# A change to a kernel

A Trainium2 kernel in Tile. Each change is traced through the code before it is run; then its result is given, and at the end why.

## The inputs

From the reference program:

~~~python
D_MODEL = 1024
BATCH = 1
SEQ = 512
DEPTH = 2
GRID_W = 64
CTX_LEN = 256
SSD_HEAD_DIM = 64
SSD_INNER = D_MODEL
SSD_HEADS = SSD_INNER // SSD_HEAD_DIM
SSD_GROUPS = 4
SSD_STATE = 128
SSD_GN = SSD_GROUPS * SSD_STATE
SSD_CONV_W = 5
SSD_CONV_DIM = SSD_INNER + 2 * SSD_GN
SSD_CHUNK = 128
NA_HEAD_DIM = 64
NA_WIDTH = D_MODEL // 2
NA_HEADS = NA_WIDTH // NA_HEAD_DIM
NA_WIN_ROWS = 8
NA_WIN_COLS = 16
DIFF_SUB_DIM = 64
DIFF_HEADS = D_MODEL // (2 * DIFF_SUB_DIM)
Q_BLOCK = 128
ROPE_BASE = 10000.0
D_FF = ((8 * D_MODEL // 3 + 255) // 256) * 256
FFN_CONV_W = 3
ALPHA = (2.0 * DEPTH) ** 0.25
BETA = (8.0 * DEPTH) ** -0.25
LN_EPS = 1e-5
RMS_EPS = 1e-5
N_EVEN = (DEPTH + 1) // 2
N_ODD = DEPTH // 2
HYB_SPLITS = [SSD_INNER, SSD_INNER + SSD_CONV_DIM, SSD_INNER + SSD_CONV_DIM + 2 * SSD_HEADS, SSD_INNER + SSD_CONV_DIM + 2 * SSD_HEADS + NA_WIDTH, SSD_INNER + SSD_CONV_DIM + 2 * SSD_HEADS + 2 * NA_WIDTH]
HYB_OUT = SSD_INNER + NA_WIDTH
~~~

The reference program's inputs, by name, type and shape:

~~~text
x: float32 [1, 512, 1024]
c: float32 [1, 1024]
ctx: float32 [1, 256, 1024]
c_ctx: float32 [1024]
ada_w: float32 [2, 1024, 6144]
ada_b: float32 [2, 6144]
ln1_g: float32 [2, 1024]
ln1_b: float32 [2, 1024]
ln2_g: float32 [2, 1024]
ln2_b: float32 [2, 1024]
ffn_w_up: float32 [2, 1024, 5632]
ffn_conv_w: float32 [2, 3, 5632]
ffn_conv_b: float32 [2, 5632]
ffn_w_down: float32 [2, 2816, 1024]
hyb_w_in: float32 [1, 1024, 4640]
ssd_conv_w: float32 [1, 5, 2048]
ssd_conv_b: float32 [1, 2048]
ssd_a_log: float32 [1, 2, 16]
ssd_dt_bias: float32 [1, 2, 16]
ssd_d: float32 [1, 2, 16]
ssd_norm_w: float32 [1, 1024]
na_rpb: float32 [1, 8, 15, 31]
hyb_w_out: float32 [1, 1536, 1024]
diff_w_in: float32 [1, 1024, 3072]
diff_lambda: float32 [1, 4, 64]
diff_subln_w: float32 [1, 128]
diff_w_out: float32 [1, 1024, 1024]
~~~

## The kernel

This version passes the check below. Parts that the changes do not touch are left out, as marked.

~~~python
import math
from contextlib import ExitStack
from itertools import chain
import numpy as np
import concourse.bass as bass
import concourse.tile as tile
from concourse import mybir
F32 = mybir.dt.float32
F32R = mybir.dt.float32r
I32 = mybir.dt.int32
AF = mybir.ActivationFunctionType
OP = mybir.AluOpType
AX = mybir.AxisListType.X
PSUM = bass.MemoryType.PSUM
DRAM = bass.MemoryType.DRAM
RIGHT = "right"
D = 1024
NX = 512
NCX = 256
NT = NX + NCX
KC = 8
GW = 64
D_FF = 2816
NF = D_FF // 128
H = 16
NEG = -1.0e30
ALPHA = (2.0 * 2) ** 0.25
LN_EPS = 1e-5
RMS_EPS = 1e-5
LAM_INIT = 0.8 - 0.6 * math.exp(-0.3 * 1)
CB_CHUNKS = [(0, 64), (64, 128), (192, 128), (320, 128), (448, 64)]
NA_BLOCKS = [((0, 1), 0, 192), ((1, 2), 64, 256), ((2, 3), 192, 256), ((3, 4), 320, 192)]
LOWER = 0
FR = 0.5
FO0 = 0.0
PREP0 = 3
AFFLOW = 0
GATEH = 2
LOP = 0
XY = 0
ORD = "C"
ZORD = (0, 1, 2)
ENG = ("AAAAAAAA", "DDDD", "PDPD")
class Ring:
    def __init__(self, *seq):
        self.seq, self.n = list(seq), 0
    def tile(self, shape, dtype, name, tag):
        pool, tag = self.seq[self.n % len(self.seq)]
        self.n += 1
        return pool.tile(shape, dtype, name=name, tag=tag)
def emit(tc, T, dbg=None):
# ... lines 52 to 55 left out
    def bcast(name, off, n, parts=128):
        t = T[name]
        return bass.AP(tensor=t.tensor, offset=t.offset + off, ap=[[0, parts], [1, n]])
    def dump(name, src):
        if name in dbg:
            nc.sync.dma_start(dbg[name], src)
    cst = enter(tc.tile_pool(name="cst", bufs=1))
    blk = enter(tc.tile_pool(name="blk", bufs=18))
    rawp = enter(tc.tile_pool(name="rawp", bufs=2))
    arp = enter(tc.tile_pool(name="arp", bufs=2))
    wf = enter(tc.tile_pool(name="wf", bufs=8))
    drp = enter(tc.tile_pool(name="drp", bufs=1, space=DRAM))
    pm2 = enter(tc.tile_pool(name="pm2", bufs=2, space=PSUM))
    MM = [(pm2, "mm")] * 2
    pmm = Ring(*MM)
    def load_c(name, shape, eng=None):
        t = cst.tile(shape, F32, name="c_" + name)
        (eng or nc.gpsimd).dma_start(t, T[name])
        return t
    cond0 = load_c("cond", [128, KC, 2], nc.sync)
    cond = cst.tile([128, KC, 32], F32, name="condp")
# ... lines 77 to 79 left out
    adab = load_c("ada_b", [128, 2, 6, KC], nc.scalar)
    Arow = cst.tile([128, 32], F32, name="Arow")
    nc.scalar.dma_start(Arow, bcast("a_log", 0, 32))
    dtb = cst.tile([128, 32], F32, name="dtb")
    nc.scalar.dma_start(dtb, bcast("dt_bias", 0, 32))
    dsk = cst.tile([128, 2, 16], F32, name="dsk")
    nc.scalar.dma_start(dsk.rearrange("p a b -> p (a b)"), bcast("ssd_d", 0, 32))
    ident, trif, trib, ones = (cons[:, i] for i in range(4))
    modT, biased = {}, set()
    scrM = drp.tile([2, 6, 2, 4, 2, 128], F32, name="scrM")
    W = (wf, "w")
    wring = [W]
    wcount = [0]
    def wchunk(src, shape, gate=None, eng=None):
        n = int(np.prod(shape))
        wp, tag = wring[wcount[0] % len(wring)]
        wcount[0] += 1
        hi = wp.tile([128, 1024], F32R, name="whi", tag=tag)
        lo = wp.tile([128, 1024], F32R, name="wlo", tag=tag)
        raw = rawp.tile([128, 1024], F32, name="raw", tag="raw")
# ... lines 100 to 104 left out
        return [t[:, :n].rearrange("p (a b) -> p a b", a=shape[0]) for t in (hi, lo)]
    def wrows(src, n, shape, eng=None):
        m = shape[0] * shape[1]
        return [wchunk(src[:, m * i:m * i + m], shape, None, eng) for i in range(n)]
    def ada_steps(l, w, h, pool, tag):
        ps = pool.tile([128, 512], F32, name="adaps", tag=tag)
        src = T["ada_w"][l].rearrange("(k p) c -> p k c", p=128)
        for k2 in range(0, KC, 2):
            raw = arp.tile([128, 2, 512], F32, name="araw", tag="ar")
            nc.sync.dma_start(raw, src[:, k2:k2 + 2, 1024 * w + 512 * h:1024 * w + 512 * h + 512])
            for i in range(2):
                for j in range(4):
                    nc.tensor.matmul(ps[32 * j:32 * j + 32, 0:128], cond[:, k2 + i, :], raw[:, i, 128 * j:128 * j + 128],
                                     start=(k2 + i == 0), stop=(k2 + i == KC - 1))
            if k2 < KC - 2:
                yield
        AB = raw[:, 0, 0:128]
        nc.scalar.copy(AB, ps[:, 0:128])
        if (l, w) not in modT:
            modT[l, w] = cst.tile([128, 2, KC], F32, name=f"mod{l}{w}")
        m = modT[l, w][:, :, 4 * h:4 * h + 4]
        for j in range(4):
            nc.sync.dma_start(scrM[l, w, h, j], AB[32 * j:32 * j + 2])
        for s in range(2):
            nc.sync.dma_start(m[:, s], scrM[l, w, h, :, s].rearrange("j p -> p j"))
        yield
    def ada(l, w, h):
        for _ in ada_steps(l, w, h, pmm, "mm"):
            pass
    def ada_first(w, q, pool):
        ps = pna.tile([128, 512], F32, name="adaps", tag="na")
        src = T["ada_w"][0].rearrange("(k p) c -> p k c", p=128)
        for k4 in range(0, KC, 4):
            raw = pool.tile([128, 4, 256], F32, name="araw", tag="st")
            nc.sync.dma_start(raw, src[:, k4:k4 + 4, 1024 * w + 256 * q:1024 * w + 256 * q + 256])
            for i in range(4):
                for j in range(4):
                    nc.tensor.matmul(ps[32 * j:32 * j + 32, 0:64], cond[:, k4 + i, :], raw[:, i, 64 * j:64 * j + 64],
                                     start=(k4 + i == 0), stop=(k4 + i == KC - 1))
        AB = raw[:, 0, 0:64]
        nc.scalar.copy(AB, ps[:, 0:64])
        if (0, w) not in modT:
            modT[0, w] = cst.tile([128, 2, KC], F32, name=f"mod0{w}")
        m = modT[0, w][:, :, 2 * q:2 * q + 2]
        nc.tensor.transpose(ps[0:64, 128:256], AB, ident)
        for r in range(2):
            nc.vector.tensor_copy(m[64 * r:64 * r + 64], ps[0:64, 128 + 32 * r:256].rearrange("p (j x) -> p x j", x=32)[:, 0:2, 0::2])
    def modv(l, w):
        t = modT[l, w]
        if (l, w) not in biased:
            biased.add((l, w))
            nc.vector.tensor_tensor(t, t, adab[:, l, w].unsqueeze(1).to_broadcast([128, 2, KC]), op=OP.add)
        return t
    def mod_params(l, which):
        sh, sc = modv(l, 3 * which), modv(l, 3 * which + 1)
        nc.vector.tensor_scalar(sc, sc, 1.0, None, op0=OP.add)
        return sc, sh
    def fold_ln(l, which, sc, sh):
        g, b = lnp[:, l, which, 0, :], lnp[:, l, which, 1, :]
        for s in range(2):
            t = cst.tile([128, KC], F32, name=f"fl{l}{which}{s}")
            nc.vector.tensor_tensor(t, sc[:, s], b, op=OP.mult)
            nc.vector.tensor_tensor(sh[:, s], sh[:, s], t, op=OP.add)
            nc.vector.tensor_tensor(sc[:, s], sc[:, s], g, op=OP.mult)
    def gate_rows(l, which, s, pool, tag, bufs=None):
        w = 3 * which + 2
        t = arp.tile([128, D], F32, name="grow", tag="ar")
        sm = scrM[l, w, :, :, s].rearrange("h j p -> (h j) p")
        nc.sync.dma_start(t.rearrange("p (a b) -> p a b", b=128), sm.unsqueeze(0).to_broadcast([128, 8, 128]))
        G = pool.tile([128, D], F32, name="G", tag=tag, bufs=bufs)
        nc.sync.dma_start(G, bcast("ada_br", (l * 6 + w) * D, D))
        nc.vector.tensor_tensor(G, G, t, op=OP.add)
        nc.scalar.activation(G, G, AF.Copy, scale=1.0 / ALPHA)
        return G
    def rsqrt_(x, pool):
        y = pool.tile([128, x.shape[1]], F32, name="rsy", bufs=4)
        nc.scalar.activation(y, x, AF.Sqrt)
        nc.vector.reciprocal(y, y)
        return y
    def alloc_u():
        ux = [blk.tile([128, 2, 512], F32R, name="ux", tag="b") for _ in range(KC)]
        uc = [blk.tile([128, 2, 2, 256], F32R, name="uc", tag="b") for _ in range(KC // 2)]
        return ux, uc
    def u_pair(u, kp, hl, tt):
        if tt < 4:
            return u[0][2 * kp + hl][:, :, 128 * tt:128 * tt + 128]
        return u[1][kp][:, hl, :, 128 * (tt - 4):128 * (tt - 4) + 128]
    def u_dst(u, kc, hl, tt):
        return u_pair(u, kc // 2, hl, tt)[:, kc % 2]
    def u_x(u, kc, hl):
        return u[0][kc // 2 * 2 + hl][:, kc % 2]
    def u_c(u, kc, hl):
        return u[1][kc // 2][:, hl, kc % 2]
    PASS = ((0, 0), (0, 1), (1, 0))
    def ct_mm(ps, w, rhs):
        n = len(PASS) * KC
        i = 0
        for kc in range(KC):
            for wi, ui in PASS:
                nc.tensor.matmul(ps, w[wi][:, kc], rhs(kc, ui), start=(i == 0), stop=(i == n - 1))
                i += 1
    def ct_x(ps, w, u, parts=1):
        m = NX // parts
        for o in range(0, NX, m):
            ct_mm(ps[:, o:o + m], w, lambda kc, ui: u_x(u, kc, ui)[:, o:o + m])
    def ct_c(ps, w, u):
        ct_mm(ps, w, lambda kc, ui: u_c(u, kc, ui))
    def tc_mm(ps, w, u, tt):
        n = len(PASS) * KC
        i = 0
        for kc in range(KC):
            for wi, ui in PASS:
                nc.tensor.matmul(ps, u_dst(u, kc, ui, tt), w[kc // 4][wi][:, kc % 4], start=(i == 0), stop=(i == n - 1))
                i += 1
    def evac(y, ps, G, hf, tmp, bs, eng):
        t = tmp.tile([128, 512], F32, name="ev", bufs=2)
        nc.vector.tensor_tensor(t, ps, G[:, 512 * hf:512 * hf + 512], op=OP.mult)
        yh = y[:, 512 * hf:512 * hf + 512]
        eng.tensor_tensor(yh, yh, t, op=OP.add)
        if bs is not None:
            nc.vector.bn_stats(bs[:, hf], yh)
    def add_ps(y, ps, hf, bs):
        yh = y[:, 512 * hf:512 * hf + 512]
        nc.vector.tensor_tensor(yh, yh, ps, op=OP.add)
        if bs is not None:
            nc.vector.bn_stats(bs[:, hf], yh)
    def new_stats(tmp):
        return tmp.tile([128, 2, 6], F32, name="bs", bufs=4)
    def mu_rs(bs, tmp):
        mv = tmp.tile([128, 2], F32, name="mv", bufs=4)
        nc.vector.bn_aggr(mv, bs.rearrange("p a b -> p (a b)"))
        ve = tmp.tile([128, 1], F32, name="ve", bufs=4)
        nc.vector.tensor_scalar(ve, mv[:, 1:2], LN_EPS / (ALPHA * ALPHA), None, op0=OP.add)
        return mv[:, 0:1], rsqrt_(ve, tmp)
    def ln_to_u(y, bs, tt, u, sc, sh, tmp, psp, tag, utag="uf", ubufs=2):
        mu, rs = mu_rs(bs, tmp)
        nb = tmp.tile([128, 1], F32, name="nb", bufs=4)
        nc.vector.scalar_tensor_tensor(nb, mu, -1.0, rs, op0=OP.mult, op1=OP.mult)
        s = 0 if tt < 4 else 1
        for kg in range(2):
            ys = y[:, 512 * kg:512 * kg + 512]
            nc.vector.tensor_scalar(ys, ys, mu, rs, op0=OP.subtract, op1=OP.mult)
            tp = psp.tile([128, 4, 128], F32, name="lntp", tag=tag)
# ... lines 248 to 250 left out
            uf = tmp.tile([128, 4, 128], F32, name="uf", tag=utag, bufs=ubufs)
# ... lines 252 to 266 left out
    def affine(y, gb):
        for c in range(0, D, 256):
            for t, op in zip(gb, (OP.mult, OP.add)):
                nc.gpsimd.tensor_tensor(y[:, c:c + 256], y[:, c:c + 256], t[:, c:c + 256], op=op)
    def gb_rows(l, which, pool, tag=None, bufs=None):
        out = []
        for i, nm in enumerate(("ln_g", "ln_b")):
            t = pool.tile([128, D], F32, name=f"gb{i}", tag=tag or f"gb{i}", bufs=bufs)
            nc.gpsimd.dma_start(t, bcast(nm, (l * 2 + which) * D, D))
            out.append(t)
        return out
    s3 = ExitStack()
    pmm.seq = MM + [(s3.enter_context(tc.tile_pool(name="pm3", bufs=1, space=PSUM)), "mm")]
    hyb = ExitStack()
    pss = hyb.enter_context(tc.tile_pool(name="pss", bufs=3, space=PSUM))
    pna = hyb.enter_context(tc.tile_pool(name="pna", bufs=2, space=PSUM))
    rr = cst.tile([128, 6], F32, name="rr")
    u = alloc_u()
    sc0 = cst.tile([128, 2, KC], F32, name="sc00")
    sh0 = cst.tile([128, 2, KC], F32, name="sh00")
    s0 = ExitStack()
    stp = s0.enter_context(tc.tile_pool(name="stp", bufs=20, side=RIGHT))
    def load_u(h):
# ... lines 290 to 296 left out
        for part, n, s in (("xT", 512, 0), ("cT", 256, 1)):
            raw = stp.tile([128, 2, n], F32, name="xraw", tag="st")
# ... lines 299 to 319 left out
    scrY = drp.tile([6, 128, D], F32, name="scrY")
    scrA = drp.tile([4, 128, NT], F32, name="scrA")
    s1 = ExitStack()
    sp = s1.enter_context(tc.tile_pool(name="sp", bufs=1))
    s2 = ExitStack()
    np_ = s2.enter_context(tc.tile_pool(name="np", bufs=1, side=RIGHT))
    sh6 = [128, 6, 32]
    dsum = sp.tile([128, 16], F32, name="dsum")
    dt = sp.tile(sh6, F32, name="dt")
    acs = sp.tile(sh6, F32, name="acs")
    sd = sp.tile(sh6, F32, name="sd")
    wst = sp.tile(sh6, F32, name="wst")
    FO = [4, 5, 0, 1, 2, 3]
    BO = [5, 4, 3, 2, 1, 0]
    cdk = sp.tile([128, 6, 2, 16], F32, name="cdk")
    scr = drp.tile([4, 6, 2, 4, 128], F32, name="scr")
    ssq = sp.tile([128, 6, 4], F32, name="ssq")
    bg = []
    def fill():
        if bg:
            ada(*bg.pop(0))
    dtc = []
    def dt_dense():
        dps = pss.tile([128, 512], F32, name="dps", tag="ax")
        ct_x(dps[0:32], dtw, u)
        dpc = pss.tile([128, 512], F32, name="dpc", tag="ax")
        ct_c(dpc[0:32, 0:256], dtw, u)
        dtc.append(blk.tile([32, NT], F32, name="dtc", tag="b"))
        nc.scalar.copy(dtc[0][:, 0:512], dps[0:32])
        nc.scalar.copy(dtc[0][:, 512:768], dpc[0:32, 0:256])
    def time_steps():
        tp = pss.tile([128, 6, 32], F32, name="dtp", tag="ax")
        for tt in range(6):
            nc.tensor.transpose(tp[:, tt], dtc[0][:, 128 * tt:128 * tt + 128], ident[0:32, 0:32])
        spt = blk.tile([128, 4, 6, 32], F32, name="spt", tag="b")
        v, e, z, z2 = (spt[:, i] for i in range(4))
        a, cd = z, z2
        nc.vector.tensor_tensor(v, tp, dtb.unsqueeze(1).to_broadcast(sh6), op=OP.add)
# ... lines 358 to 372 left out
        cps = pss.tile(sh6, F32, name="cps", tag="ax")
        nc.tensor.matmul(cps[:, :, 0:16], trif, a[:, :, 0:16], start=True, stop=True)
        nc.tensor.matmul(cps[:, :, 16:32], trib, a[:, :, 16:32], start=True, stop=True)
        tps = pss.tile(sh6, F32, name="tps", tag="ax")
# ... lines 377 to 386 left out
        aT = blk.tile([48, NT], F32, name="aT", tag="b")
        for c0, cn in ((0, 4), (4, 2)):
            ap_ = pss.tile([128, 4, 128], F32, name="aps", tag="ax")
# ... lines 390 to 400 left out
        nc.vector.tensor_tensor(dsum, dsk[:, 0], dsk[:, 1], op=OP.add)
    def conv5(ci, src, n, dst):
        nc.scalar.activation(dst, src, AF.Identity, bias=scw[:, ci, 5:6], scale=scw[:, ci, 2:3])
        for tap in (0, 1, 3, 4):
            d = tap - 2
            lo, hi_ = max(0, -d), n - max(0, d)
            nc.vector.scalar_tensor_tensor(dst[:, lo:hi_], src[:, lo + d:hi_ + d], scw[:, ci, tap:tap + 1], dst[:, lo:hi_],
                                           op0=OP.mult, op1=OP.add)
    def xbc_slab(src, cis, tmp, outs):
        pl, tg = (pss, "ax") if cis[0] == 0 else (pmm, "mm")
        pc = pl.tile([128, 2, 256], F32, name="pc", tag=tg)
        for i, ci in enumerate(cis):
            px = pl.tile([128, 512], F32, name="px", tag=tg)
# ... lines 414 to 416 left out
            o = blk.tile([128, NT], F32, name="xt", tag="b") if tmp else sp.tile([128, NT], F32, name="xc", tag="xc", bufs=4)
            if i == 1 and cis != (8, 12):
                fill()
            conv5(ci, px, 512, o[:, 0:512])
            conv5(ci, pc[:, i], 256, o[:, 512:768])
            nc.scalar.activation(o, o, AF.Silu)
            outs.append(o)
            yield
    def dense_ssd(g):
        BC, X = [], []
        yield from xbc_slab(T["w_bc"][g], (8 + g, 12 + g), False, BC)
        yield from xbc_slab(T["w_x"][g], (2 * g, 2 * g + 1), True, X)
        if g == 0:
            time_steps()
        dense[g] = BC, X
        yield
    def dense_z(g):
        w = wrows(T["w_z"][g], 2, (4, 256))
        for t2 in ZORD:
            pz = pmm.tile([128, 2, 256], F32, name="pz", tag="mm")
            zt = sp.tile([128, 2, 256], F32, name="zs", tag="zs", bufs=3)
            for i in range(2):
                tc_mm(pz[:, i], w, u, 2 * t2 + i)
            nc.scalar.activation(zt, pz, AF.Silu)
            for i in range(2):
                zs[g, 2 * t2 + i] = zt[:, i]
            yield
    def x_rows(g):
        BC, X = dense[g]
        xs = []
        for t2 in range(3):
            p = pna.tile([128, 2, 256], F32, name="xtp", tag="na")
            for i in range(2):
                for j in range(2):
                    tt = 2 * t2 + i
                    nc.tensor.transpose(p[:, i, 128 * j:128 * j + 128], X[j][:, 128 * tt:128 * tt + 128], ident)
            xt = sp.tile([128, 2, 256], F32, name="xs", tag="xs", bufs=4)
            nc.scalar.copy(xt, p)
            xs += [xt[:, 0], xt[:, 1]]
            if XY:
                yield
        rows[g] = BC, xs
        yield
    def ssd_group(g, BC, xs):
        Bc, Cc = BC
        hs = slice(4 * g, 4 * g + 4)
        Bt = sp.tile([128, 6, 128], F32, name="Bt", bufs=1)
        for c0, cn in ((0, 4), (4, 2)):
            p = pss.tile([128, 4, 128], F32, name="btp", tag="ax")
# ... lines 466 to 469 left out
        PVb = [blk.tile([128, 2, 2, 4, 64], F32, name="PV", tag="b") for _ in range(3)]
        PV = [PVb[k // 2][:, k % 2] for k in range(5)]
# ... lines 472 to 474 left out
        def scaled(c, w, name, eng):
            xd = sp.tile([128, 2, 4, 64], F32, name=name, tag="f2", bufs=4)
            eng.tensor_tensor(xd, xs[c].rearrange("p (h q) -> p h q", q=64).unsqueeze(1).to_broadcast(b4),
                              w[:, c, :, hs].unsqueeze(3).to_broadcast(b4), op=OP.mult)
            return xd
        xw = {}
        for k in range(5):
            for c in (FO[k], BO[k]):
                if c not in xw:
                    xw[c] = scaled(c, wsg, "xw", nc.gpsimd)
            p = pss.tile([128, 2, 256], F32, name="Sps", tag="ax")
            nc.tensor.matmul(p[:, 0], Bt[:, FO[k]], xw[FO[k]][:, 0].rearrange("p h q -> p (h q)"), start=True, stop=True)
            nc.tensor.matmul(p[:, 1], Bt[:, BO[k]], xw[BO[k]][:, 1].rearrange("p h q -> p (h q)"), start=True, stop=True)
            pv = PV[k].rearrange("p d h q -> p d (h q)")
            if k == 0:
                nc.scalar.copy(pv, p)
            else:
                nc.gpsimd.tensor_tensor(PV[k], PV[k - 1], cdk[:, k, :, hs].unsqueeze(3).to_broadcast(b4), op=OP.mult)
                nc.vector.tensor_tensor(pv, pv, p, op=OP.add)
            yield
        for c in (4, 5, 0, 1, 2, 3):
            E = blk.tile([128, 2, 4, 128], F32, name="E", tag="b")
            base = scr[g, c].rearrange("d h l -> (d h l)")
            nc.gpsimd.dma_start(E.rearrange("p d h l -> p (d h l)"), base.unsqueeze(0).to_broadcast([128, 1024]))
            nc.gpsimd.affine_select(out=E[:, 0], in_=E[:, 0], pattern=[[0, 4], [1, 128]], compare_op=OP.is_ge,
                                    fill=NEG, base=0, channel_multiplier=-1)
            nc.gpsimd.affine_select(out=E[:, 1], in_=E[:, 1], pattern=[[0, 4], [-1, 128]], compare_op=OP.is_ge,
                                    fill=NEG, base=0, channel_multiplier=1)
# ... lines 503 to 506 left out
            M = E[:, 0]
# ... lines 508 to 510 left out
            gp = pss.tile([128, 512], F32, name="gp", tag="ax")
# ... lines 512 to 514 left out
            op_ = pss.tile([128, 2, 256], F32, name="op", tag="ax")
            t1 = sp.tile([128, 2, 4, 64], F32, name="t1", tag="f2", bufs=4)
# ... lines 517 to 523 left out
            xD = sp.tile([128, 4, 64], F32, name="xD", tag="xD", bufs=2)
            nc.gpsimd.tensor_tensor(xD, xs[c].rearrange("p (h q) -> p h q", q=64),
                                    dsum[:, hs].unsqueeze(2).to_broadcast([128, 4, 64]), op=OP.mult)
            for d in ds_:
                nc.gpsimd.tensor_tensor(xD, xD, t1[:, d], op=OP.add)
            dg = gp[:, 128:384].rearrange("p (h q) -> p h q", q=64)
            for h in range(4):
                nc.tensor.matmul(dg[:, h], M[:, h], xs[c][:, 64 * h:64 * h + 64], start=True, stop=True)
            nc.vector.tensor_tensor(xD, xD, dg, op=OP.add)
            yf = xD.rearrange("p h q -> p (h q)")
            nc.vector.tensor_tensor(yf, yf, zs.pop((g, c)), op=OP.mult)
            nc.gpsimd.dma_start(scrY[c, :, 256 * g:256 * g + 256], yf)
            nc.scalar.activation(t1[:, 0].rearrange("p h q -> p (h q)"), yf, AF.Square, accum_out=ssq[:, c, g:g + 1])
            yield
    def cbm(t, o=0):
        return t[:, o:o + 512].rearrange("p (cb r c) -> p r cb c", cb=8, r=8)
    def nat(t):
        return t[:, 0:512].rearrange("p (r cb c) -> p r cb c", cb=8, r=8)
    def dense_na(p):
        q = np_.tile([128, NT], F32, name="q")
        k = np_.tile([128, NT], F32, name="k")
        v = np_.tile([128, NT], F32, name="v")
        for i, (dst, sc_) in enumerate(((q, 0.125), (k, 1.0), (v, 1.0))):
            w = wchunk(T["w_qkv"][p, i], (KC, 128))
            px = pmm.tile([128, 512], F32, name="px", tag="mm")
            ct_x(px, w, u)
            pc = pmm.tile([128, 512], F32, name="pc", tag="mm")
            ct_c(pc[:, 0:256], w, u)
            for r in range(0, 8, 4):
                nc.scalar.activation(cbm(dst)[:, r:r + 4], nat(px)[:, r:r + 4], AF.Copy, scale=sc_)
            nc.scalar.activation(dst[:, 512:768], pc[:, 0:256], AF.Copy, scale=sc_)
            yield
        fill()
        densen[p] = q, k, v
        yield
    toks = CB_CHUNKS + [(512, 128), (640, 128)]
    HALF = (slice(0, 64), slice(64, 128))
    def split_qk(q, k):
        Kh = [np_.tile([128, NT], F32R, name=f"nKh{e}") for e in range(2)]
        Kl = np_.tile([128, NT], F32R, name="nKl")
        Q = [np_.tile([128, NT], F32R, name=f"nQ{e}") for e in range(2)]
        for e in range(2):
            nc.any.tensor_copy(Kh[e][HALF[e]], k[HALF[e]])
            nc.scalar.copy(Q[e][HALF[e]], q[HALF[e]])
            nc.vector.tensor_tensor(Q[e][HALF[1 - e]], q[HALF[e]], Q[e][HALF[e]].bitcast(F32), op=OP.subtract)
            nc.any.tensor_copy(Kh[e][HALF[1 - e]], Kh[e][HALF[e]].bitcast(F32))
            nc.gpsimd.tensor_tensor(Kl[HALF[e]], k[HALF[e]], Kh[e][HALF[e]].bitcast(F32), op=OP.subtract)
        return Q, Kh, Kl
    def na_unit(Q, Kh, Kl, V, qo, segs, chunks, bias, out, pool, tp_, nb):
        n = sum(m for _, m in segs)
        Ss = []
        for e in range(2):
            S = pool[0].tile([128, 512], F32, name="S", tag=pool[1])
            o = 0
            for k0, m in segs:
                nc.tensor.matmul(S[:, o:o + m], Q[e][:, qo:qo + 128], Kh[e][:, k0:k0 + m], start=True, stop=False)
                nc.tensor.matmul(S[:, o:o + m], Q[e][HALF[e], qo:qo + 128], Kl[HALF[e], k0:k0 + m], start=False, stop=True)
                o += m
            if bias is not None:
                m = segs[0][1]
                nc.vector.tensor_tensor(S[:, 0:m], S[:, 0:m], bias[:, e, 256 - m:256], op=OP.add)
            P = tp_.tile([128, 512], F32, name="P", bufs=nb)
            nm = tp_.tile([128, 2], F32, name="nm", bufs=2 * nb)
            nc.vector.tensor_reduce(nm[:, 0:1], S[:, 0:n], axis=AX, op=OP.max, negate=True)
            nc.scalar.activation(P[:, 0:n], S[:, 0:n], AF.Exp, bias=nm[:, 0:1], accum_out=nm[:, 1:2])
            nc.vector.reciprocal(nm[:, 1:2], nm[:, 1:2])
            nc.vector.tensor_scalar(P[:, 0:n], P[:, 0:n], nm[:, 1:2], None, op0=OP.mult)
            PT = S.rearrange("p (c q) -> p c q", q=128)
            o = 0
            for i, c in enumerate(chunks):
                m = toks[c][1]
                nc.tensor.transpose(PT[0:m, i], P[:, o:o + m], ident)
                o += m
            Pt = tp_.tile([128, 4, 128], F32, name="Pt", bufs=nb)
            i = 0
            while i < len(chunks):
                m = toks[chunks[i]][1]
                j = i
                while j < len(chunks) and toks[chunks[j]][1] == m:
                    j += 1
                nc.any.tensor_copy(Pt[0:m, i:j], PT[0:m, i:j])
                i = j
            Ss.append((S, Pt))
        av = Ss[0][0][:, 0:128]
        for e in range(2):
            hp = HALF[e]
            for i, c in enumerate(chunks):
                m = toks[c][1]
                nc.tensor.matmul(av[hp], V[0:m, c, hp], Ss[e][1][0:m, i], start=(i == 0), stop=(i == len(chunks) - 1))
        out(av)
    def na_pair(p, q, k, v, pools, tp_=None, nb=2):
        tp_ = tp_ or np_
        QK = split_qk(q, k)
        V = np_.tile([128, 7, 128], F32, name="V")
        for grp in ((1, 2, 3, 5), (6, 0, 4)):
            tp = pna.tile([128, 4, 128], F32, name="vtp", tag="na")
# ... lines 620 to 626 left out
        def out(o, av):
            at_ = np_.tile([128, 128], F32, name="att", bufs=2)
            nc.scalar.copy(at_, av)
            nc.sync.dma_start(scrA[p, :, o:o + 128], at_)
        for b in range(4):
            chunks, k0, nl = NA_BLOCKS[b]
            bt = tp_.tile([128, 2, 256], F32, name="bt", bufs=nb // 2)
            nc.sync.dma_start(bt, T["na_bias"][p, b])
            na_unit(*QK, V, 128 * b, [(k0, nl), (512, 256)], chunks + (5, 6), bt,
                    lambda av: out(128 * b, av),
                    pools[b % len(pools)], tp_, nb)
            yield
        for t in range(2):
            na_unit(*QK, V, 512 + 128 * t, [(512, 256)], (5, 6), None,
                    lambda av: out(512 + 128 * t, av), pools[t % len(pools)], tp_, nb)
            yield
    def run(gens, filler=(), lower=LOWER):
        filler = iter(filler)
        gens = list(gens)
        i = 0
        while gens:
            for g in list(gens):
                if next(g, g) is g:
                    gens.remove(g)
            i += 1
            p = tc.cur_priority
            tc.cur_priority = p + lower
            if int(i * FR + FO0) > int((i - 1) * FR + FO0):
                next(filler, None)
            tc.cur_priority = p
        for _ in filler:
            pass
    dt_dense()
    PNA = (pna, "na")
    dense, densen, rows, zs = {}, {}, {}, {}
    bg[:] = [(0, w, h) for w in (2, 4, 3, 5) for h in range(2)]
    for _ in chain(*([dense_ssd(0), x_rows(0)] if ORD == "A" else [dense_ssd(0), dense_z(0), x_rows(0)])):
        pass
    for g in range(4):
        gens = [ssd_group(g, *rows[g])]
        if g > 0:
            gens.append(na_pair(g - 1, *densen[g - 1], [PNA]))
        fl = []
        for o in {"A": "zdxn", "B": "dnxz", "C": "dxnz", "D": "dznx", "E":"dzxn", "F": "dnzx"}[ORD]:
            if o == "z" and (ORD == "A" or g < 3):
                fl.append(dense_z(g if ORD == "A" else g + 1))
            if o == "n":
                fl.append(dense_na(g))
            if o in "dx" and g < 3:
                fl.append((dense_ssd if o == "d" else x_rows)(g + 1))
        run(gens, chain(*fl))
    N = densen[3]
    while bg:
        fill()
    ssr = sp.tile([128, 6], F32, name="ssr")
    nc.vector.tensor_reduce(ssr, ssq, axis=AX, op=OP.add)
# ... lines 683 to 686 left out
    op4 = s4.enter_context(tc.tile_pool(name="op4", bufs=1))
    s5 = ExitStack()
    np2 = s5.enter_context(tc.tile_pool(name="np2", bufs=1))
    nw = op4.tile([128, D], F32, name="nw")
# ... lines 691 to 693 left out
    G = [gate_rows(0, 0, s, op4, f"G{s}") for s in range(2)]
    acts, atts, Yt = {}, {}, {}
    def prep_y(tt):
        yr = arp.tile([128, D], F32, name="yr", tag="ar")
        nc.sync.dma_start(yr, scrY[tt])
        nc.vector.scalar_tensor_tensor(yr, yr, rr[:, tt:tt + 1], nw, op0=OP.mult, op1=OP.mult)
        acts[tt] = [blk.tile([128, KC, 128], F32R, name=f"act{i}", tag="b") for i in range(2)]
        for kg in range(2):
            tp = pss.tile([128, 4, 128], F32, name="ytp", tag="ax")
            for q in range(4):
                nc.tensor.transpose(tp[:, q], yr[:, 512 * kg + 128 * q:512 * kg + 128 * q + 128], ident)
            ks = slice(4 * kg, 4 * kg + 4)
            nc.scalar.copy(acts[tt][0][:, ks], tp)
            nc.vector.tensor_tensor(acts[tt][1][:, ks], tp, acts[tt][0][:, ks].bitcast(F32), op=OP.subtract)
    def prep_att(p):
        ar_ = op5.tile([128, NT], F32, name="ar", bufs=2)
        nc.sync.dma_start(ar_, scrA[p])
        atts[p] = [op5.tile([128, NT], F32R, name=f"att{p}{i}") for i in range(2)]
        hi, lo = atts[p]
        for r in range(0, 8, 4):
            hr, ar = nat(hi)[:, r:r + 4], cbm(ar_)[:, r:r + 4]
            nc.scalar.copy(hr, ar)
            nc.vector.tensor_tensor(nat(lo)[:, r:r + 4], ar, hr.bitcast(F32), op=OP.subtract)
        nc.scalar.copy(hi[:, 512:768], ar_[:, 512:768])
        nc.vector.tensor_tensor(lo[:, 512:768], ar_[:, 512:768], hi[:, 512:768].bitcast(F32), op=OP.subtract)
    def load_res(tt):
        Yt[tt] = blk.tile([128, D], F32, name="y", tag="b")
        nc.sync.dma_start(Yt[tt], T["x_tc"][128 * tt:128 * tt + 128])
    def out_y():
        for hf in range(2):
            w = [wchunk(T["w_out"][hf, s], (2, 512)) for s in range(3)]
            for tt in range(6):
                ps = pmm.tile([128, 512], F32, name="po", tag="mm")
                m = 0
                for kt in range(6):
                    for wi, ui in PASS:
                        nc.tensor.matmul(ps, acts[tt][ui][:, kt], w[kt // 2][wi][:, kt % 2], start=(m == 0), stop=(m == 17))
                        m += 1
                evac(Yt[tt], ps, G[0 if tt < 4 else 1], hf, op4, None, nc.gpsimd)
                yield
    def out_att():
# ... lines 735 to 737 left out
        for tt in range(6):
            bs = new_stats(op4)
            for hf in range(2):
                ps = pmm.tile([128, 512], F32, name="po", tag="mm")
# ... lines 742 to 757 left out
    op5 = s2.enter_context(tc.tile_pool(name="op5", bufs=1, side=RIGHT))
    wx2 = s2.enter_context(tc.tile_pool(name="wx2", bufs=4, side=RIGHT))
# ... lines 760 to 768 left out
    six = enter(tc.tile_pool(name="six", bufs=2, side=RIGHT))
    def ffn(l, u, Y, with_ctx, u_next, last, close, pieces=()):
        n = NT if with_ctx else NX
        sR = ExitStack()
        fR = sR.enter_context(tc.tile_pool(name=f"fR{l}", bufs=1, side=RIGHT))
        acts = {}
        fcw = fR.tile([128, 2 * NF, 4], F32, name="fcw")
        nc.sync.dma_start(fcw, T["fcw"][:, l])
        def conv3(ci, src, m, dst):
            f = fcw[:, ci]
            nc.scalar.activation(dst, src, AF.Identity, bias=f[:, 3:4], scale=f[:, 1:2])
            for tap in (0, 2):
                d = tap - 1
                lo, hi_ = max(0, -d), m - max(0, d)
                nc.vector.scalar_tensor_tensor(dst[:, lo:hi_], src[:, lo + d:hi_ + d], f[:, tap:tap + 1], dst[:, lo:hi_],
                                               op0=OP.mult, op1=OP.add)
        def up(j, parts):
            hv = []
            if with_ctx:
                pc = pmm.tile([128, 2, 256], F32, name="fpc", tag="mm")
            for i in range(2):
                w = wchunk(T["w_up"][l, j, i], (KC, 128))
                px = pmm.tile([128, 512], F32, name="fpx", tag="mm")
                ct_x(px, w, u, parts)
                o = fR.tile([128, n], F32, name=f"cv{i}", tag=f"cv{i}", bufs=2)
                conv3(j + NF * i, px, 512, o[:, 0:512])
                hv.append(o)
                if with_ctx:
                    ct_c(pc[:, i], w, u)
                    conv3(j + NF * i, pc[:, i], 256, o[:, 512:768])
            val, gt = hv
            nc.scalar.activation(gt, gt, AF.Silu)
            nc.vector.tensor_tensor(val, val, gt, op=OP.mult)
            if not with_ctx or j % 6 < 4:
                at_ = fR.tile([128, 2, n], F32R, name="fact", bufs=4 if with_ctx else 6)
            else:
                at_ = six.tile([128, 2, n], F32R, name="fact", tag="six")
            nc.scalar.copy(at_[:, 0], val)
            nc.gpsimd.tensor_tensor(at_[:, 1], val, at_[:, 0].bitcast(F32), op=OP.subtract)
            acts[j] = at_
        def down(gs):
# ... lines 810 to 813 left out
            for tt in range(n // 128):
                bs = new_stats(fL) if tail else None
                for hf in range(2):
                    ps = pd.tile([128, 512], F32, name="pdn", tag="ax")
# ... lines 818 to 845 left out
        NG = NF // 2
        up(0, 2)
        up(1, 2)
        close()
        sL = ExitStack()
        fL = sL.enter_context(tc.tile_pool(name=f"fL{l}", bufs=1))
        if last:
            pmm.seq = MM + [(sL.enter_context(tc.tile_pool(name="pm3", bufs=1, space=PSUM)), "mm")]
        pd = sL.enter_context(tc.tile_pool(name=f"pd{l}", bufs=3, space=PSUM))
        pt = sL.enter_context(tc.tile_pool(name=f"pt{l}", bufs=2, space=PSUM))
        G = [gate_rows(l, 1, s, fL, f"G{s}") for s in range(2 if with_ctx else 1)]
        steps = (x for p in pieces for x in ada_steps(*p, pt, "lt"))
        def bgstep(n):
            for _ in range(n):
                next(steps, None)
        if not pieces:
            wring[:] = [W, W, W, W, (arp, "ar")]
        for gi in range(1, NG):
            up(2 * gi, 2 if gi < 2 else 1)
# ... lines 865 to 878 left out
    def close_hyb():
        s4.close()
        hyb.close()
# ... lines 882 to 884 left out
    def d_v(hp):
        w = wrows(T["w_dv"][hp], 2, (4, 256), nc.gpsimd if hp == 0 and LOP else None)
        V = six.tile([128, 6, 256], F32, name="dV", tag="six")
        for tt in range(6):
            pv = pmm.tile([128, 512], F32, name="pv", tag="mm")
            tc_mm(pv[:, 0:256], w, u, tt)
            nc.scalar.copy(V[:, tt], pv[:, 0:256])
            yield V
    def take(gen, n):
        for _ in range(n):
            v = next(gen)
        return v
    V = take(d_v(0), 6)
    sL.close()
    sR.close()
    pmm.seq = MM
    s3.close()
    s6 = ExitStack()
    pax = s6.enter_context(tc.tile_pool(name="dax", bufs=2, space=PSUM))
    pS = s6.enter_context(tc.tile_pool(name="dS", bufs=2, space=PSUM))
    s7 = ExitStack()
    dp = s7.enter_context(tc.tile_pool(name="dp", bufs=1))
    rope = dp.tile([128, 2, NX], F32, name="rope")
    nc.sync.dma_start(rope, T["rope"])
    lamt = dp.tile([128, 4, 64], F32, name="lamt", tag="qraw", bufs=2)
    nc.sync.dma_start(lamt.rearrange("p a b -> p (a b)"), bcast("lam", 0, 256))
    lp = dp.tile([128, 2, 64], F32, name="lp", tag="dsq", bufs=2)
    ls = dp.tile([128, 2], F32, name="ls")
    nlam = dp.tile([128, 1], F32, name="nlam")
# ... lines 914 to 919 left out
    dss = dp.tile([128, 8, 4], F32, name="dss")
    ds0 = dp.tile([128, 8, 4], F32, name="ds0")
    rso = dp.tile([128, 8, 4], F32, name="rso")
    def rot(px, scale, r):
        raw = dp.tile([128, NX], F32, name="qraw", tag="qraw", bufs=2)
        nc.scalar.activation(raw, px, AF.Copy, scale=scale)
        sw = dp.tile([128, NX], F32, name="qsw", tag="qsw", bufs=1)
        for b in range(4):
            s = b ^ 1
            nc.scalar.dma_start(sw[32 * b:32 * b + 32], raw[32 * s:32 * s + 32])
        nc.vector.tensor_tensor(r, raw, rope[:, 0], op=OP.mult)
        nc.gpsimd.tensor_tensor(sw, sw, rope[:, 1], op=OP.mult)
        nc.vector.tensor_tensor(r, r, sw, op=OP.add)
    def d_qk(h):
        w = wchunk(T["w_dqk"][h, 1], (KC, 128))
        pk = pmm.tile([128, 512], F32, name="pk", tag="mm")
        ct_x(pk, w, u, 2 if h < 2 else 1)
        rk = dp.tile([128, NT], F32, name="rk", bufs=1)
        rot(pk, 1.0, rk[:, 0:NX])
        pc = pmm.tile([128, 512], F32, name="dpc", tag="mm")
# ... lines 940 to 942 left out
        pq = pmm.tile([128, 512], F32, name="pq", tag="mm")
        ct_x(pq, w, u, 2 if h < 2 else 1)
        Kh = [dp.tile([128, NT], F32R, name=f"Kh{e}", bufs=2) for e in range(2)]
        Kl = dp.tile([128, NT], F32R, name="Kl", bufs=2)
# ... lines 947 to 950 left out
        rq = dp.tile([128, NX], F32, name="rq", tag="rq", bufs=1)
        rot(pq, 0.125, rq)
        Q = [dp.tile([128, NX], F32R, name=f"Q{e}", bufs=2) for e in range(2)]
# ... lines 954 to 957 left out
    def d_head(h, Q, Kh, Kl, V, filler=()):
        filler = iter(filler)
        ob = dp.tile([128, 4, 128], F32, name="ob", bufs=3)
        for tt in range(4):
            ts = slice(128 * tt, 128 * tt + 128)
            Ss = [pS.tile([128, 1024], F32, name="dSp", tag="S") for e in range(2)]
# ... lines 964 to 971 left out
            sums = (ds0[:, h, tt:tt + 1], dp.tile([128, 1], F32, name="ds1", bufs=4))
            for e in range(2):
                nm = dp.tile([128, 1], F32, name="dnm", bufs=6)
                nc.vector.tensor_reduce(nm, Ss[e][:, 0:768], axis=AX, op=OP.max, negate=True)
                P = dp.tile([128, NT], F32, name="dP", bufs=4)
# ... lines 977 to 982 left out
            At = dp.tile([128, 6, 128], F32, name="At", bufs=2)
            for c0, cn in ((0, 4), (4, 2)):
                tp = pax.tile([128, 4, 128], F32, name="atp", tag="ax")
# ... lines 986 to 988 left out
            o = pax.tile([128, 512], F32, name="avp", tag="ax")
            for c in range(6):
                nc.tensor.matmul(o[:, 0:128], At[:, c], V[:, c, 128 * (h % 2):128 * (h % 2) + 128], start=(c == 0), stop=(c == 5))
            sq = dp.tile([128, 128], F32, name="dsq", tag="dsq", bufs=2)
# ... lines 993 to 995 left out
        for _ in filler:
# ... lines 997 to 1000 left out
    def d_prep(h, obs=None):
# ... lines 1002 to 1010 left out
        for i in range(2):
            if obs:
                ob = obs[i]
            else:
                ob = (blk if h else dp).tile([128, 4, 128], F32, name="ob", tag="b" if h else "ob", bufs=None if h else 3)
                nc.sync.dma_start(ob, scrO[h + i])
            nc.vector.tensor_tensor(ob, ob, rso[:, h + i].unsqueeze(2).to_broadcast([128, 4, 128]), op=OP.mult)
            at_ = blk.tile([128, 2, 512], F32R, name="dact", tag="b")
            tp = (pax if h == 6 else pmm).tile([128, 512], F32, name="otp", tag="ax" if h == 6 else "mm")
# ... lines 1020 to 1025 left out
    def d_out(hs, acts, wr=W, last=False):
# ... lines 1027 to 1030 left out
        for tt in range(4):
            bs = new_stats(dp) if last else None
            for hf in range(2):
                ps = pmm.tile([128, 512], F32, name="dpo", tag="mm")
# ... lines 1035 to 1044 left out
    scrO = drp.tile([8, 128, 4, 128], F32, name="scrO")
    qn = d_qk(0)
    if GATEH < 0:
        G = gate_rows(1, 0, 0, arp, "ar")
    obs = []
    filler, acts = (), []
    for h in range(8):
# ... lines 1052 to 1063 left out
        if h % 2 == 1:
            V = Vn
        if h == GATEH:
            G = gate_rows(1, 0, 0, arp, "ar")
# ... lines 1068 to 1079 left out
    u5 = ([blk.tile([128, 2, 512], F32R, name="u5", tag="b") for k in range(KC)], None)
    for _ in d_out((4, 5, 6, 7), acts + d_prep(6, obs), W, True):
# ... lines 1082 to 1086 left out
    pmm.seq = MM + [(pax, "ax")] * 2
# ... lines 1088 to 1091 left out
def _tiles(w, cols):
    k = w.shape[0] // 128
    return w[:, cols].reshape(k, 128, len(cols)).transpose(1, 0, 2)
def _consts():
    p = np.arange(128)
    s, l = p[:, None], p[None, :]
    c = np.zeros((128, 4, 128), np.float32)
    c[:, 0] = s == l
    c[:, 1] = s <= l
    c[:, 2] = s >= l
    c[:, 3] = 1.0
    return c
def _rope():
    t = np.arange(NX)
    inv = np.float32(10000.0) ** (-np.arange(16, dtype=np.float32) / np.float32(16))
    row = (t // GW).astype(np.float32)
    col = (t % GW).astype(np.float32)
    ang = np.concatenate([row[:, None] * inv, col[:, None] * inv], axis=-1)
    cos, sin = np.cos(ang).T, np.sin(ang).T
    r = np.zeros((128, 2, NX), np.float32)
    for b in range(4):
        r[32 * b:32 * b + 32, 0] = cos
        r[32 * b:32 * b + 32, 1] = -sin if b % 2 == 0 else sin
    return r
# ... lines 1116 to 1119 left out
        _, k0, nl = NA_BLOCKS[b]
# ... lines 1121 to 1131 left out
def prep(inp):
    f = {k: np.asarray(v) for k, v in inp.items()}
    A = {}
# ... lines 1135 to 1160 left out
    ar = np.arange
# ... lines 1162 to 1173 left out
    FLAT = {"w_z": 1, "w_x": 2, "w_bc": 2, "w_qkv": 2, "w_out": 2, "w_up": 3, "w_dqk": 2, "w_dv": 1}
# ... lines 1175 to 1178 left out
def kernel(**inputs):
# ... lines 1180 to 1183 left out
    T = {}
    for k, a in arrays.items():
        T[k] = nc.dram_tensor("in_" + k, a.shape, mybir.dt.from_np(a.dtype), kind="ExternalInput").ap()
    T["out"] = nc.dram_tensor("out_0", (NX, D), F32, kind="ExternalOutput").ap()
# ... lines 1188 to 1192 left out
~~~

## The check

Each version is built for the chip and then run in the instruction-level simulator with its race detector on. The run must end, and the outputs must be finite and agree with the reference within bounds. A version can fail by a data race, a semaphore race, a deadlock, NaN or inf, wrong values, a read of memory that it has not written, or a refusal by the build. The simulator fills memory that was never written with NaN and refuses most reads of bytes that still belong to an earlier tile. Tile gives a tile its slot at its first write; tiles of one tag take their slots in the order in which the code first writes them, while other ready work may be reordered; a deadlock over slots is found when the kernel is built. The race detector takes semaphore waits and drains, with what follows from them, as order. Queue order serves between TensorE's matmuls and transposes, except in the row-tile case below; on another engine it does not order a compute instruction's write after an earlier compute instruction's read, whatever the distance. It also counts as data races, when nothing orders them, two engines on one PSUM bank and 32-partition quadrant, reads included; two matmuls from different row tiles of one tiling mode into one bank and quadrant; and two Pool instructions in which different Q7 cores both read or both write the same 16 partitions, the cores being counted from each operand's start partition. A wait on an engine's compute instruction covers its earlier compute instructions. Most reads of SBUF or PSUM bytes last written under another tensor's name are refused, padding included.

## Change 1, to the kernel above

~~~diff
--- before.py
+++ after.py
@@ -127,6 +127,33 @@
             nc.sync.dma_start(scrM[l, w, h, j], AB[32 * j:32 * j + 2])
         for s in range(2):
             nc.sync.dma_start(m[:, s], scrM[l, w, h, :, s].rearrange("j p -> p j"))
+        yield
+    def ada_dve(l, w, h, accp, pool, tag):
+        ns = 2 if w < 2 else 1
+        acc = accp.tile([128, 2, 512], F32, name="acc", bufs=1)
+        src = T["ada_w"][l].rearrange("(k p) c -> p k c", p=128)
+        for k2 in range(0, KC, 2):
+            raw = arp.tile([128, 2, 512], F32, name="araw", tag="ar")
+            nc.sync.dma_start(raw, src[:, k2:k2 + 2, 1024 * w + 512 * h:1024 * w + 512 * h + 512])
+            for i in range(2):
+                for s in range(ns):
+                    cs = cond[:, k2 + i, s:s + 1]
+                    if k2 + i == 0:
+                        nc.vector.tensor_scalar(acc[:, s], raw[:, i], cs, None, op0=OP.mult)
+                    else:
+                        nc.vector.scalar_tensor_tensor(acc[:, s], raw[:, i], cs, acc[:, s], op0=OP.mult, op1=OP.add)
+            if k2 < KC - 2:
+                yield
+        ps = pool.tile([128, 512], F32, name="adaps", tag=tag)
+        for s in range(ns):
+            for j in range(4):
+                nc.tensor.matmul(ps[:, 4 * s + j:4 * s + j + 1], acc[:, s, 128 * j:128 * j + 128], ones[:, 0:1], start=True, stop=True)
+        if (l, w) not in modT:
+            modT[l, w] = cst.tile([128, 2, KC], F32, name=f"mod{l}{w}")
+        m = modT[l, w][:, :, 4 * h:4 * h + 4]
+        nc.vector.tensor_copy(m[:, 0:ns], ps[:, 0:4 * ns].rearrange("p (s j) -> p s j", s=ns))
+        if w in (2, 5):
+            nc.sync.dma_start(scrM[l, w, h, :, 0].rearrange("j p -> p j"), m[:, 0])
         yield
     def ada(l, w, h):
         for _ in ada_steps(l, w, h, pmm, "mm"):
@@ -854,7 +881,7 @@
         pd = sL.enter_context(tc.tile_pool(name=f"pd{l}", bufs=3, space=PSUM))
         pt = sL.enter_context(tc.tile_pool(name=f"pt{l}", bufs=2, space=PSUM))
         G = [gate_rows(l, 1, s, fL, f"G{s}") for s in range(2 if with_ctx else 1)]
-        steps = (x for p in pieces for x in ada_steps(*p, pt, "lt"))
+        steps = (x for p in pieces for x in ada_dve(*p, fL, pt, "lt"))
         def bgstep(n):
             for _ in range(n):
                 next(steps, None)
~~~

### Trace

1. The diff, hunk by hunk.
 - Hunk 1 adds generator `ada_dve(l, w, h, accp, pool, tag)`. New SBUF tile `acc` [128, 2, 512] F32 (4096 bytes per partition, bufs=1, in `accp`). The `araw` tiles stay in `arp`, tag "ar". One PSUM tile `adaps` comes from `pool` under `tag`, with columns 0..4*ns-1 used. `modT[l, w]` is written by VectorE at `m[:, 0:ns]`; `scrM[l, w, h, :, 0]` is written by DMA only for w in (2, 5).
 - The `yield` that ended `ada_steps` is shown as added and the following one as kept, so `ada_steps` is unchanged.
 - Hunk 2 changes `steps` in `ffn` to call `ada_dve(*p, fL, pt, "lt")`. `ada_first` and `ada` keep their old paths.

2. Which (l, w) reach the new path? `bg[:] = [(0, w, h) for w in (2, 4, 3, 5) for h in range(2)]` serves layer 0 through `ada`, and `ada_first` serves `modT[0, w]`. The call passing `pieces` is left out. `gate_rows(1, 0, 0, arp, "ar")` needs scrM[1,2], and `ffn`'s `gate_rows(l, 1, s, ...)` needs scrM[1,5] when l=1. No printed line computes layer 1 otherwise, so pieces supply layer 1.

3. Arithmetic, first trip: k2=0, i=0, `acc[:, s] = raw[:, 0] * cond[:, 0, s:s+1]`. Next, i=1: `acc = raw[:,1]*cond[:,1,s] + acc`. A middle trip, k2=4, adds chunks 4 and 5; the last, k2=6, adds 6 and 7. So acc[p, s, c] is the sum over k of ada_w[128k+p, c]*cond[p,k,s]. Is column s of `cond` the right one? The old code took rows `AB[32 * j:32 * j + 2]` as s=0,1, which are the columns 0,1 of the stationary `cond`. The index agrees.

4. Partition reduction: `matmul(ps[:, 4*s+j:...+1], acc[:, s, 128j:128j+128], ones[:, 0:1], start=True, stop=True)`. The stationary operand is [128,128], the moving [128,1], the output [128,1]; out[c] = sum over p of acc[p, s, 128j+c]. Columns run s=0: 0..3, s=1: 4..7. Does a later `start=True` damage an earlier column? The Trainium skill on PSUM says the flag clears bits over the bank's region, not data, and no column is accumulated again. The values remain. All are full 128-row tiles, so there is no row-tile collision.

5. Copy out: `ps[:, 0:4*ns].rearrange("p (s j) -> p s j", s=ns)` is [128, ns, 4] and `m[:, 0:ns]` is [128, ns, 4]. VectorE reads one PSUM input and writes fp32 SBUF, which is legal. The wait from matmul to copy is Tile's.

6. Operand legality on VectorE. `tensor_scalar` takes SBUF raw and a [128,1] pointer; `scalar_tensor_tensor` takes raw, pointer and acc, all fp32 beginning at partition 0. The in-place `acc` has the identical access pattern for input and output. A following instruction reads what the preceding wrote (i=0 then i=1 on the same s), which Tile's tracked dependencies order. No different-quadrant pair arises.

7. Slots. `acc` has one slot: piece n+1's first write must wait for piece n's eight (or four) matmuls, which were emitted earlier in code. Can a wait circle form? The matmuls of piece n need only acc n and a "lt" slot, of which there are two; `adaps` is now obtained after all loads and freed by one copy, so it is held for less time than before. `araw` loads at k2=0,2,4,6 rotate over two "ar" slots, released by VectorE reads. No later writer is needed by an earlier reader here.

8. Space. `fL` grows by 4096 bytes per partition. The pools alive with it include partly printed ones, so the total cannot be formed. It stays open, as a moderate build risk.

9. Gates. For w=2, h=0: `scrM[1,2,0,:,0]` as "p j" [128,4] receives `m[:, 0]` [128,4]; element (j,p) gets m[p,0,j], the inverse of the old load. `gate_rows` reads `scrM[l, w, :, :, s]`, with s=0 only in the printed layer-1 calls: `gate_rows(1, 0, 0, ...)`, and `range(2 if with_ctx else 1)` where the last layer should have no context. So unwritten s=1 rows are not read there, so far as printed.

10. Shift and scale. Who writes `modT[1, w][:, 1, :]` for w=3 and 4? With w=3, `ns = 1`: the only write is `m[:, 0:1]`, over h=0 and h=1 covering [:, 0, 0:8]. Of the 16 elements per partition, 8 (s=1) have no writer. The tile is new: `modT[l, w] = cst.tile([128, 2, KC], ...)`, with no memset. The old path wrote both, by `for s in range(2): nc.sync.dma_start(m[:, s], ...)`; these two loads and their guarantee are gone.

11. Is that half ever read? `mod_params(l, 1)` calls `modv(l, 3)` and `modv(l, 4)`, and `modv` runs `nc.vector.tensor_tensor(t, t, adab[:, l, w]...to_broadcast([128, 2, KC]), op=OP.add)` on the whole tile, s=1 included. `sc` then gets `tensor_scalar(sc, sc, 1.0, ...)` over the whole tile, and `fold_ln` loops `for s in range(2)`. None of these narrows to ns. For w=0,1, ns=2 and the tile is full; for w=2,5 the gates bypass `modv`.

12. Is `mod_params(1, 1)` called? Its call site is left out, but layer 1's FFN input `u5` must be modulated by shift 3 and scale 4, and `mod_params` is the only printed route to them. The read happens whichever schedule Tile picks.

13. What does the read meet? `cst` was opened first with bufs=1 and each mod tile has its own name, so nothing printed put another tile there. The bytes were never written: filled with NaN in the simulator. Only s=0 is consumed by the last FFN, so the output might stay finite, but the instruction itself reads unwritten memory.

14. Weighing. The sums, matmuls, gate scatter and slots hold. Space is unknown. The certain fault is `modv(1, 3)` or `modv(1, 4)` adding bias over the never-written context half, met before layer 1's FFN. The check names a read of unwritten memory as a failure. Forecast: a refusal at that read of unwritten memory.

Verdict before the run: it reads memory that it has not written, or goes out of bounds (chance of passing: 10 in 100).

### Result

The version read memory that it had not written, or went out of bounds.

~~~text
RuntimeError: Attempt to read data for sbuf tensor mod14_10113 (id: 1018) accessed memory that's partially uninitialized
~~~

## Trying a fix

Steps 10 and 11 found this fault. The message's `mod14_10113` is `modT[1, 4]`: `ns = 2 if w < 2 else 1` leaves its `s=1` half without a writer, while `modv` reads all of it. `mod13` has the same gap. A repair can supply both context halves; correcting `ns` once also serves `mod_params` and `fold_ln`.

~~~diff
--- before.py
+++ after.py
@@ -130,5 +130,5 @@
         yield
     def ada_dve(l, w, h, accp, pool, tag):
-        ns = 2 if w < 2 else 1
+        ns = 1 if w in (2, 5) else 2
         acc = accp.tile([128, 2, 512], F32, name="acc", bufs=1)
         src = T["ada_w"][l].rearrange("(k p) c -> p k c", p=128)
~~~

For `w` 3 and 4 the copy now fills both halves over `h` 0 and 1, so `modv` meets written bytes with real sums. Gates 2 and 5 keep one half, and the printed readers of `scrM` take only that half. `acc` already has two columns of 512 and `ps` uses 8 columns, so space and slots stay as built. What remains is the gate store into `scrM`, or a left-out reader of a gate's second half. Both seem unlikely; a pass is expected. Chance of passing: 88 in 100.

The patched version passed the check.

The run confirms that `ns = 1 if w in (2, 5) else 2` cures the fault, with sums and gates within bounds; nothing was run on a chip. It gives up the one-column saving for `w` 3 and 4; narrowing `modv`, `mod_params` and `fold_ln` for layer 1's `w` 3 and 4 alone should keep it. The forecast's "printed readers of `scrM`" holds for layer 1 only: `gate_rows(0, 0, s, ...)` takes both halves, which `ada` fills.

## Why change 1 failed

The rule that decides the case is that every byte a VectorE instruction such as this bias add reads must have been written, whether or not its result is used later. It comes from the check. Before the change, the loads of `ada_steps` under `for s in range(2)` gave both halves a writer.

On a chip the s=1 half would hold stale bytes, but the operations are elementwise. `ln_to_u` takes `s = 0 if tt < 4 else 1` and `d_out` has `for tt in range(4)`, so the printed lines use s=0 alone. Likely only the checker objects, though parts of those functions are left out (not run).

The trace in hindsight. Steps 10 and 11 decided it. Step 12 rested on a left-out call site; the message confirms that the scale tile is read. Step 13's remark that only s=0 is consumed also leans on partly left-out code, and the patched version's run does not settle it, since that version fills s=1 with real sums. Step 8's open space doubt was settled by the first run, as the version was built and ran up to this read. The pass of the patched version bears out the sums of steps 3 to 5, the slots of step 7 and the gate path of step 9, within the bounds of the check.

To carry over. When a producer is narrowed to fewer columns of a tile, check every whole-tile reader, such as a bias add or a loop over `range(2)`, for the columns that lost their writer, even if their results are never used.
